# A change to a kernel

A Trainium2 kernel in raw Bass. Each change is traced through the code before it is run; then its result is given, and at the end why.

## The inputs

From the reference program:

~~~python
D_MODEL = 1024
BATCH = 1
SEQ = 1024
DEPTH = 2
N_A_LAYERS = DEPTH // 2
N_B_LAYERS = DEPTH - N_A_LAYERS
M_HEADS = 4
M_V_DIM = D_MODEL // M_HEADS
M_QK_DIM = M_V_DIM // 2
M_CHUNK = 128
GATE_CAP = 15.0
M_IN_DIM = 2 * M_HEADS * M_QK_DIM + 2 * D_MODEL + 2 * M_HEADS
A_HEADS = 16
A_KV_HEADS = 4
A_GROUP = A_HEADS // A_KV_HEADS
A_HEAD_DIM = 64
WINDOW = 128
ROPE_DIM = A_HEAD_DIM // 4
ROPE_THETA = 500000.0
D_FF = 4 * D_MODEL
DEEPNORM_ALPHA = (2 * DEPTH) ** 0.25
DEEPNORM_BETA = (8 * DEPTH) ** -0.25
LN_EPS = 1e-5
RMS_EPS = 1e-6
N_MOD = 6
kernel_name = "yoco_mlstm_swa_sink_hybrid"
F32 = jnp.float32
_drawn_inputs = setup_inputs
def setup_inputs(seed: int = 0) -> dict:
    key = jax.random.key(seed)
    ks = jax.random.split(key, 24)
    nrm = jax.random.normal
    D = D_MODEL
    kv_dim = A_KV_HEADS * A_HEAD_DIM
    x = nrm(ks[0], (BATCH, SEQ, D), F32)
    c = nrm(ks[1], (BATCH, D), F32)
    offsets = jax.random.randint(ks[2], (BATCH, 1), 0, 1024, dtype=jnp.int32)
    positions = offsets + jnp.arange(SEQ, dtype=jnp.int32)[None, :]
    ada_w = nrm(ks[3], (DEPTH, D, N_MOD * D), F32) * (0.1 * D ** -0.5)
    ada_b = nrm(ks[4], (DEPTH, N_MOD * D), F32) * 0.01
    kv_ada_w = nrm(ks[5], (D, 2 * D), F32) * (0.1 * D ** -0.5)
    kv_ada_b = nrm(ks[6], (2 * D,), F32) * 0.01
    a_w_in = nrm(ks[7], (N_A_LAYERS, D, M_IN_DIM), F32) * D ** -0.5
    b_i = nrm(ks[8], (N_A_LAYERS, M_HEADS), F32) * 0.01
    b_f = jnp.linspace(3.0, 6.0, M_HEADS, dtype=F32)[None, :] + nrm(ks[9], (N_A_LAYERS, M_HEADS), F32) * 0.01
    a_b_gates = jnp.concatenate([b_i, b_f], axis=-1)
    a_norm_w = 1.0 + 0.02 * nrm(ks[10], (N_A_LAYERS, D), F32)
    a_w_out = nrm(ks[11], (N_A_LAYERS, D, D), F32) * (D ** -0.5 * DEEPNORM_BETA)
    w_k = nrm(ks[12], (D, kv_dim), F32) * D ** -0.5
    w_v = nrm(ks[13], (D, kv_dim), F32) * (D ** -0.5 * DEEPNORM_BETA)
    w_kv = jnp.concatenate([w_k, w_v], axis=-1)
    b_w_q = nrm(ks[14], (N_B_LAYERS, D, A_HEADS * A_HEAD_DIM), F32) * D ** -0.5
    b_sinks = nrm(ks[15], (N_B_LAYERS, A_HEADS), F32) * 0.5
    b_w_o = nrm(ks[16], (N_B_LAYERS, A_HEADS * A_HEAD_DIM, D), F32) * ((A_HEADS * A_HEAD_DIM) ** -0.5 * DEEPNORM_BETA)
    mlp_w_up = nrm(ks[17], (DEPTH, D, D_FF), F32) * D ** -0.5
    mlp_w_down = nrm(ks[18], (DEPTH, D_FF, D), F32) * (D_FF ** -0.5 * DEEPNORM_BETA)
    ln_g = 1.0 + 0.02 * nrm(ks[19], (2 * DEPTH, D), F32)
    ln_b = 0.02 * nrm(ks[20], (2 * DEPTH, D), F32)
    return {"x": x, "c": c, "positions": positions, "ada_w": ada_w, "ada_b": ada_b,
            "kv_ada_w": kv_ada_w, "kv_ada_b": kv_ada_b, "a_w_in": a_w_in, "a_b_gates": a_b_gates,
            "a_norm_w": a_norm_w, "a_w_out": a_w_out, "w_kv": w_kv, "b_w_q": b_w_q,
            "b_sinks": b_sinks, "b_w_o": b_w_o, "mlp_w_up": mlp_w_up, "mlp_w_down": mlp_w_down,
            "ln_g": ln_g, "ln_b": ln_b}
def setup_inputs(seed=0):
    import zlib
    import numpy as np
    out = dict(_drawn_inputs(seed))
    spreads = {}
    factors = {'ada_b': 4.497,
     'kv_ada_w': 4.989,
     'kv_ada_b': 30.505,
     'a_norm_w': 26.567,
     'b_sinks': 38.656}
    for name, (base, spread) in spreads.items():
        noise = np.random.default_rng([zlib.crc32(name.encode()), seed]).standard_normal(out[name].shape)
        drawn = base * np.exp(spread * noise) if base else spread * noise
        out[name] = __import__('jax').numpy.asarray(drawn.astype(out[name].dtype))
    for name, factor in factors.items():
        out[name] = (out[name] * factor).astype(out[name].dtype)
    return out
~~~

## The kernel

This version passes the check below. Parts that the changes do not touch are left out, as marked.

~~~python
import math
from contextlib import ExitStack
import numpy as np
import concourse.bass as bass
from concourse import mybir
F32 = mybir.dt.float32
F32R = mybir.dt.float32r
I32 = mybir.dt.int32
ALU = mybir.AluOpType
ACT = mybir.ActivationFunctionType
P = 128
S = 1024
D = 1024
DFF = 4 * D
T = S // P
K = D // P
HALF = 512
H = 4
DV = D // H
HC = H * T
AH = 16
UNITS = AH // 4 * T
HD = 64
GROUP = 4
# ... lines 25 to 35 left out
SC_M0, SH_M0, G_M0, SH_F0, SC_F0, G_F0, SH_KV, SC_KV, SH_M1, SC_M1, G_M1, SH_F1, SC_F1, G_F1 = range(14)
NVEC = 14
W_QK, W_V, W_O, W_OUT, W_MLP0 = 0, 8, 16, 24, 32
# ... lines 39 to 41 left out
W_OP = W_Q + 8
# ... lines 43 to 45 left out
RING = 3
# ... lines 47 to 64 left out
    before = [x for x in range(w) if slot_of(x) == slot_of(w)]
# ... lines 66 to 138 left out
ENGINES, FIRST = group_engines()
# ... lines 140 to 160 left out
TR_HS, TR_LN0, TR_KV, TR_Q, TR_LN2 = (T * i for i in range(5))
LAG = 2
def build(nc, stream, early, xt, x, consts, out):
    ctx = ExitStack()
    def sb(name, shape, dt=F32, where=ctx):
        return where.enter_context(nc.sbuf_tensor(name, shape, dt))
    def sem(name):
        return ctx.enter_context(nc.semaphore(name))
    with ctx:
        resid = sb("resid", [P, T, H * (DV + 1)])
# ... lines 171 to 184 left out
        ident = sb("ident", [P, P])
# ... lines 186 to 188 left out
        stats = sb("stats", [P, 2, 12])
# ... lines 190 to 192 left out
        nmr = sb("nmr", [P, 2, 1])
        sumsq, factor, mean = stats[:, 1, 4:4 + H], stats[:, 1, 0:H], stats[:, 0, H:2 * H]
        with ExitStack() as a:
            cstate = sb("cstate", [P, H, DV + 1], where=a)
        gate_row = sb("gate_row", [P, H * (DV + 1)])
        with ExitStack() as a:
            negm = sb("negm", [HC, P], where=a)
# ... lines 200 to 205 stand in the diff
            sinks = sb("sinks", [P, AH], where=a)
            posi = sb("posi", [P, T], I32, where=a)
# ... lines 208 to 218 stand in the diff
        lnrows = sb("lnrows", [P, 2, D])
        sb("pad", [P, 8])
        with ExitStack() as a:
            qk = sb("qk", [P, T, D], where=a)
        with ExitStack() as a:
            hhi = sb("hhi", [P, 4, S], F32R, where=a)
            with ExitStack() as b:
                h_whole = sb("h_whole", [P, 4, S], where=b)
            hlo = sb("hlo", [P, 4, S], F32R, where=a)
        with ExitStack() as a:
            kt = sb("kt", [P, 2, S], where=a)
            vv = sb("vv", [P, T, 4 * HD], where=a)
            probs = sb("probs", [P, 3, GROUP, 2 * P], where=a)
            mask = sb("mask", [P, 2 * P], where=a)
            rtmp = sb("rtmp", [P, 2, 8, ROT], where=a)
            att = sb("att", [P, 3, 6, GROUP], where=a)
        aux = sb("aux", [P, 8 * D])
# ... lines 236 to 241 stand in the diff
        early_sum = sem("early_sum")
        loads_used = sem("loads_used")
        scaled = sem("scaled")
        hi_ready = sem("hi_ready")
        released = sem("released")
        group_done = sem("group_done")
        act_evac = sem("act_evac")
# ... lines 249 to 253 left out
        pool_step = sem("pool_step")
        sum_done = sem("sum_done")
        sum_read = sem("sum_read")
        gate_m = sem("gate_m")
        u_made = sem("u_made")
        u_hi = sem("u_hi")
        u_ready = sem("u_ready")
# ... lines 261 to 268 stand in the diff
        num_done = sem("num_done")
        ss_ready = sem("ss_ready")
        ms_ready = sem("ms_ready")
        rms_ready = sem("rms_ready")
        f_ready = sem("f_ready")
        hs_ready = sem("hs_ready")
        state_done = sem("state_done")
        c_updated = sem("c_updated")
# ... lines 277 to 321 left out
            def mark(self, ins):
                ins.then_inc(self.sem, 1)
                self.n += 1
                self.eng.wait_ge(self.sem, self.n)
        def wait_evac(eng, g, i=0, per=0):
# ... lines 327 to 329 left out
            count, s = (ACT_BEFORE, act_evac) if ENGINES[before] == "A" else (DVE_BEFORE, dve_evac)
            eng.wait_ge(s, count[before] + 1 + per * i)
        def o_group(nh, t):
            return FIRST["o0"] + t if nh == 0 else FIRST["o1a" if t < 2 else "o1b"] + t - (0 if t < 2 else 2)
        def half_group(name, t):
            return FIRST[name + "a"] + t if t < 4 else FIRST[name + "b"] + t - 4
        def kv_group(t):
            return FIRST["kva"] + t if t < 3 else FIRST["kvb"] + t - 3
# ... lines 338 to 344 stand in the diff
                SIDE.append(("q", (n + 3) // 2))
            if n % 2 == 0 and n >= 4:
                SIDE.append(("o", (n - 4) // 2))
        SIDE.append(("o", UNITS // 2 - 1))
        def loaded(eng, n, i=0, per=0):
            eng.wait_ge(stage_loaded[n % 2], 16 * (n // 2 + 1) + 8 * per * i)
        block = ctx.enter_context(nc.Block())
        @block.sync
        def _(sp):
# ... lines 354 to 356 left out
            for k in range(K):
                sp.dma_start(resid[:, k, 0:S], xt[k]).then_inc(xt_in, 16)
# ... lines 359 to 363 left out
                    sp.dma_start(stage[:, b, :], stream[2 * i + b]).then_inc(stage_loaded[b], 16)
            for t in range(T):
                sp.wait_ge(final_ready, t + 1)
                sp.dma_start(out[t * P:(t + 1) * P, :], resid[:, t, 0:D]).then_inc(stored, 16)
            sp.wait_ge(stored, 16 * T)
        @block.gpsimd
# ... lines 370 to 379 stand in the diff
            pool.wait_ge(state_done, H * (T - 1))
            for t in range(T):
                pool.dma_start(resid[:, t, 0:D], x[t * P:(t + 1) * P, :]).then_inc(x_in, 16)
            def load_rows(j):
                for r, src in enumerate(("ln_g", "ln_b")):
                    pool.dma_start(lnrows[:, r, :], consts[src][j].partition_broadcast(P)).then_inc(rows_in, 16)
# ... lines 386 to 395 left out
            def spill(t):
                pool.wait_ge(xhat_ready, T + t + 1)
                pool.dma_start(resid_dram[t], resid[:, t, 0:D]).then_inc(spilled, 16)
            pool.wait_ge(hs_ready, H * T)
            pool.dma_start(sinks[:], consts["sinks"].partition_broadcast(P)).then_inc(rope_in, 16)
            pool.dma_start(posi[:], consts["positions"]).then_inc(rope_in, 16)
            pool.dma_start(turns[:, 0, :], consts["inv_freq"].partition_broadcast(P)).then_inc(rope_in, 16)
# ... lines 403 to 414 left out
            for t in range(T):
                pool.wait_ge(side_t, SIDE.index(("o", 2 * t + 1)) + 1)
                pool.dma_start(resid[:, t, 0:D], resid_dram[t]).then_inc(resid_in, 16)
# ... lines 418 to 430 left out
        def _(act):
            for dst, name in ((ident[:], "ident"), (mods[:], "mod_bias"), (fcols[:], "fcols"),
                              (pair_sum[:], "pair_sum"), (gw[:], "gate_w")):
                act.dma_start(dst, consts[name]).then_inc(consts_in, 16)
            act.dma_start(gt[:, 0, :], consts["gate_b"].partition_broadcast(P)).then_inc(consts_in, 16)
            act.wait_ge(c_in, 16)
            act.activation(cs[:, 1, :], cs[:, 0, :], ACT.Exp, scale=-1.0).then_inc(gate_e, 1)
            act.wait_ge(consts_in, 96)
            act.activation(gws[:, :, 0:8], gw[:], ACT.Copy).then_inc(gate_e, 1)
            def split(n, w, i=0, per=0):
# ... lines 441 to 450 left out
                act.activation(whi[:, slot_of(w), :], stage[:, n % 2, :], ACT.Copy).then_inc(hi_ready, 1)
            def splits(*blocks):
                for w in blocks:
                    split(NUMBER["w", w], w)
            def first_u(half):
                cut = slice(half * HALF, (half + 1) * HALF)
                for k in range(K):
                    act.wait_ge(u_made, K * half + k + 1)
                    act.activation(uhi[:, k, cut], resid[:, k, cut], ACT.Copy).then_inc(u_hi, 1)
# ... lines 460 to 463 left out
            def evac_qk(n):
                for half in range(2):
                    g = FIRST["qk"] + 2 * n + half
                    act.wait_ge(group_done, g + 1)
                    act.activation(qk[:, 4 * half:4 * half + 4, n * P:(n + 1) * P],
                                   ps[:, g % RING, :].rearrange("p (c t) -> p c t", c=4), ACT.Copy,
                                   scale=1.0 if n < H else 1.0 / math.sqrt(P)).then_inc(act_evac, 1)
# ... lines 471 to 473 left out
            act.activation(scratch[0:16], ps[0:16, X:X + 2, :], ACT.Copy).then_inc(gate_e, 1)
            evac_qk(1)
            act.wait_ge(gate_v, 3)
            act.activation(gt[:, 2, :], gt[:, 1, :], ACT.Tanh, scale=1.0 / CAP).then_inc(gate_e, 1)
            act.wait_ge(gate_v, 4)
            act.activation(gt[:, 2, 0:HC], gt[:, 1, HC:2 * HC], ACT.Exp, scale=-1.0).then_inc(gate_e, 1)
            act.wait_ge(gate_v, 5)
            act.activation(gt[:, 3, 0:HC], gt[:, 2, HC:2 * HC], ACT.Ln).then_inc(gate_e, 1)
            splits(7)
            evac_qk(2)
            splits(8)
            evac_qk(3)
            splits(9)
            evac_qk(4)
            splits(10)
            row = scratch[0:HC].rearrange("p a (b n) -> p (a b) n", n=P)
            act.wait_ge(gate_v, 10)
            act.activation(winter[:], row[:, 4, :], ACT.Exp, scale=-1.0, bias=m_prev_col)
            act.activation(row[:, 5, :], row[:, 3, :], ACT.Exp, bias=negm[:, P - 1:P])
            act.activation(row[:, 6, :], row[:, 7, :], ACT.Exp, scale=-1.0).then_inc(gate_e, 1)
# ... lines 494 to 500 stand in the diff
                    act.wait_ge(gated, T * nh + t - 1)
# ... lines 502 to 534 stand in the diff
                act.wait_ge(tr_done, 2 * (event + t) + 1)
                for k in range(4):
                    last = act.activation(u_whole[:, k, cut], ps[:, X + 2 * (t % 2), k * P:(k + 1) * P],
                                          ACT.Identity, scale=mul[:, k:k + 1],
                                          bias=0.0 if add is None else add[:, k:k + 1])
                last.then_inc(tr_taken[0], 1)
                for j in range(2):
                    act.wait_ge(tr_taken[j], event + t + 1)
                    act.activation(uhi[:, 4 * j:4 * j + 4, cut], u_whole[:, 4 * j:4 * j + 4, cut],
                                   ACT.Copy).then_inc(ut_hi, 1)
            def make_gate_row(g):
                for half in range(2):
                    act.wait_ge(group_done, g + half + 1)
                    act.activation(gate_row[:, half * HALF:(half + 1) * HALF], ps[:, (g + half) % RING, :],
                                   ACT.Identity, bias=ones[:, 0:1]).then_inc(act_evac, 1)
            def make_xhat(ln, t):
                act.wait_ge(ln_ready, T * ln + t + 1)
                act.activation(resid[:, t, 0:D], resid[:, t, 0:D], ACT.Identity,
                               scale=rstd[:, t % 2, :], bias=nmr[:, t % 2, :]).then_inc(xhat_ready, 1)
# ... lines 554 to 577 left out
            def mlp_up(first, w0, load0, h0, i=0, per=0):
                for u in range(8):
# ... lines 580 to 582 left out
                    act.activation(h_whole[:, f, cut], ps[:, (first + u) % RING, :], ACT.Relu).then_inc(act_evac, 1)
                    act.wait_ge(relu_sq, h0 + u + 1 + 8 * i)
                    act.activation(hhi[:, f, cut], h_whole[:, f, cut], ACT.Copy).then_inc(h_hi, 1)
# ... lines 586 to 603 left out
            def evac_kt(t):
                act.wait_ge(kt_done, t + 1)
                act.activation(kt[:, :, t * P:(t + 1) * P],
                               ps[:, M, 0:2 * P].rearrange("p (m n) -> p m n", m=2), ACT.Copy).then_inc(kt_evac, 1)
# ... lines 608 to 618 left out
            def take_q(pair):
                m = pair % 2
                act.wait_ge(side_t, SIDE.index(("q", pair)) + 1)
                if pair >= 2:
                    act.wait_ge(scores, pair - 1)
                act.activation(acc[:, m * HALF:(m + 1) * HALF], ps[:, X + 3, :], ACT.Copy,
                               scale=1.0 / math.sqrt(HD)).then_inc(q_taken, 1)
            def exps(n):
                lo, small = P if n < 4 else 0, att[:, n % 3]
                act.wait_ge(max_ready, n + 1)
                for g in range(GROUP):
                    act.activation(probs[:, n % 3, g, lo:], probs[:, n % 3, g, lo:], ACT.Exp,
                                   bias=small[:, 1, g:g + 1], accum_out=small[:, 2, g:g + 1])
                act.activation(small[:, 4, :], small[:, 3, :], ACT.Exp).then_inc(exp_ready, 1)
# ... lines 633 to 639 left out
            def out_hi(pair):
                b, m = pair // 2, pair % 2
                act.wait_ge(side_t, SIDE.index(("o", pair)) + 1)
                act.activation(uhi[:, 4 * m:4 * m + 4, b * P:(b + 1) * P],
                               ps[:, X + 3, :].rearrange("p (k n) -> p k n", k=4), ACT.Copy).then_inc(at_hi, 1)
# ... lines 645 to 678 left out
        def _(v):
# ... lines 680 to 695 left out
            def adas(vec, ks=range(K)):
                for k in ks:
                    if k == 0 and vec:
                        v.wait_ge(sum_done, vec)
                    ada(NUMBER["ada", vec, k], k)
            def take_mod(vec, i=0):
                v.wait_ge(sum_done, vec + 1 + i)
                dst = mods[:, vec + i, :]
                v.tensor_tensor(dst, ps[:, M, 0:K], dst, ALU.add).then_inc(sum_read, 1)
            def scale(n, w, i=0, per=0):
                if is_scaled(w):
                    loaded(v, n, i, per)
                    src = stage[:, n % 2, :]
                    gate = gate_row[:, 0:D]
                    if W_OUT <= w < W_MLP0 or W_OP <= w < W_MLP1:
                        nh = (w - W_OUT if w < W_MLP0 else w - W_OP) // 4
                        src = src.rearrange("p (k n) -> p k n", k=2)
                        gate = gate[:, nh * HALF:(nh + 1) * HALF].unsqueeze(1).to_broadcast([P, 2, HALF])
                    v.tensor_tensor(src, src, gate, ALU.mult).then_inc(scaled, 1)
# ... lines 715 to 718 left out
            def preps(*blocks):
                for w in blocks:
                    scale(NUMBER["w", w], w)
                    low(NUMBER["w", w], w)
            def modulation(j, sc, sh, ln=None, inv=1.0):
                v.wait_ge(sum_read, max(sc, sh) + 1)
# ... lines 725 to 745 left out
            for vec, total in ((SC_M0, acc[:]), (SH_M0, gate_row[:, 0:D])):
                for k in range(K):
                    g, part = 2 * vec + k // 4, slice(k % 4 * D, (k % 4 + 1) * D)
# ... lines 749 to 757 left out
            v.wait_ge(gate_e, 2)
            v.tensor_tensor(gws[:, :, 8:16], gw[:], fr(gws[:, :, 0:8]), ALU.subtract).then_inc(gate_v, 1)
# ... lines 760 to 768 left out
            v.tensor_tensor(gt[:, 1, :].rearrange("p (g t) -> p g t", t=T),
                            ps[:, M, 0:T * 8].rearrange("p (t g) -> p g t", g=8),
                            gt[:, 0, :].rearrange("p (g t) -> p g t", t=T), ALU.add).then_inc(gate_v, 1)
            v.wait_ge(gate_e, 4)
            v.tensor_scalar(gt[:, 1, :], gt[:, 2, :], CAP, None, ALU.mult).then_inc(gate_v, 1)
            v.wait_ge(gate_e, 5)
            e, e1, rest, log = gt[:, 2, 0:HC], gt[:, 2, HC:2 * HC], gt[:, 3, HC:2 * HC], gt[:, 3, 0:HC]
            v.tensor_scalar(e1, e, 1.0, None, ALU.add).then_inc(gate_v, 1)
            v.wait_ge(gate_v, 5)
            step.mark(v.tensor_scalar(rest, e1, -1.0, None, ALU.add))
            step.mark(v.tensor_tensor(rest, e, rest, ALU.subtract))
            v.wait_ge(gate_e, 6)
# ... lines 781 to 783 left out
            v.tensor_scalar(gt[:, 1, HC:2 * HC], log, -1.0, None, ALU.mult).then_inc(gate_v, 1)
# ... lines 785 to 791 left out
            v.tensor_tensor_scan(row[:, 4, :], row[:, 3, :], row[:, 3, :], MASKED, ALU.max,
                                 ALU.max).then_inc(gate_v, 1)
# ... lines 794 to 800 left out
            for h in range(H):
                part = slice(h * T, (h + 1) * T)
# ... lines 803 to 805 left out
            v.tensor_copy(m_prev.rearrange("p (h t) -> p h t", t=T)[:, :, 1:T],
                          m_row.rearrange("p (h t) -> p h t", t=T)[:, :, 0:T - 1]).then_inc(gate_v, 1)
# ... lines 808 to 810 left out
            step.mark(v.tensor_copy(m_prev_col, ps[0:HC, M, 0:1]))
            step.mark(v.tensor_scalar(row[:, 4, :], row[:, 4, :], m_prev_col, None, ALU.max))
            v.tensor_scalar(negm[:], row[:, 4, :], -1.0, None, ALU.mult).then_inc(gate_v, 1)
            v.tensor_tensor(row[:, 7, :], row[:, 2, :], row[:, 4, :], ALU.add).then_inc(gate_v, 1)
            preps(10)
            adas(G_M0, range(4, K))
            v.memset(cstate[:], 0.0)
            v.wait_ge(gate_m, 6)
            v.tensor_copy(cols[:], ps[:, M, 0:5 * HC].rearrange("p (a n) -> p a n", a=5)).then_inc(gate_v, 1)
            v.memset(resid[:].rearrange("p t (h n) -> p t h n", h=H)[:, :, :, DV:DV + 1], 1.0)
            preps(11, 12, 13)
            take_mod(G_M0)
            def evac_v(nh, t):
                g = FIRST["v"] + T * nh + t
# ... lines 825 to 830 stand in the diff
                    preps(14, 15)
                evac_v(0, t)
            for t in range(T):
                evac_v(1, t)
                adas(SC_F0, range(t, t + 1))
                if t == 0:
# ... lines 837 to 882 stand in the diff
            preps(22, 23)
            def diagonal(vec):
                v.wait_ge(sum_read, vec + 1)
                for k in range(K):
                    last = v.tensor_scalar(acc[:, k * P:(k + 1) * P], ident[:], mods[:, vec, k:k + 1], None,
                                           ALU.mult)
                last.then_inc(diag_ready, 1)
            def gate_row_made(name):
                v.wait_ge(act_evac, ACT_BEFORE[FIRST[name] + 2])
            def take_u(event, t, mul, add):
                cut = slice(t * P, (t + 1) * P)
                v.wait_ge(tr_done, 2 * (event + t) + 2)
                for k in range(4):
                    src = ps[:, X + 2 * (t % 2) + 1, k * P:(k + 1) * P]
# ... lines 897 to 902 left out
            def make_lo(event, t):
                for j in range(2):
                    v.wait_ge(ut_hi, 2 * (event + t) + j + 1)
# ... lines 906 to 924 left out
            def norm(ln, t):
# ... lines 926 to 931 left out
                v.bn_aggr(moments[:, j, :], stats[:, j, :]).then_inc(moments_ready, 1)
            def add_out(g, t, nh, alpha):
                v.wait_ge(group_done, g + 1)
                dst = resid[:, t, nh * HALF:(nh + 1) * HALF]
# ... lines 936 to 976 left out
            def affine(ln, t):
                v.wait_ge(rows_ready, ln + 1)
                step.mark(v.tensor_tensor(resid[:, t, 0:D], resid[:, t, 0:D], lnrows[:, 0, :], ALU.mult))
                v.tensor_tensor(resid[:, t, 0:D], resid[:, t, 0:D], lnrows[:, 1, :], ALU.add).then_inc(h_written, 1)
            def affine_turned(ln, event, t):
                v.wait_ge(tr_done, 2 * (event + t) + 2)
                affine(ln, t)
            def mlp_chunk(first, w0, load0, h0, i=0, per=0, with_ada=False, tail=None, residual=None):
                for u in range(8):
# ... lines 986 to 989 left out
                    v.wait_ge(act_evac, ACT_BEFORE[first + u] + 1 + 8 * i)
# ... lines 991 to 1000 left out
                for d in range(16):
                    t, nh = d // 2, d % 2
# ... lines 1003 to 1008 left out
                    dst = resid[:, t, nh * HALF:(nh + 1) * HALF]
# ... lines 1010 to 1044 left out
            def rotate(src, dst, heads, t):
                def table(a, n):
                    return rope[:, t, a:a + n].unsqueeze(1).to_broadcast([P, heads, n])
                part = rtmp[:, :, 0:heads, :]
# ... lines 1049 to 1053 left out
            def finish_rotation(dst, heads):
                part = rtmp[:, :, 0:heads, :]
                v.tensor_tensor(dst[:, :, 0:ROT], part[:, 0], part[:, 1], ALU.add).then_inc(roped, 1)
            for t in range(T):
# ... lines 1058 to 1063 left out
                src = ps[:, g % RING, :].rearrange("p (h d) -> p h d", d=HD)
                if t >= 2:
                    v.wait_ge(kt_done, t - 1)
                dst = probs[:, t % 2, 0, :].rearrange("p (h d) -> p h d", d=HD)
# ... lines 1068 to 1081 left out
            for nh in range(2):
                for t in range(T):
# ... lines 1084 to 1088 left out
                    dst = resid[:, t, nh * HALF:(nh + 1) * HALF].rearrange("p (h d) -> p h d", d=HD)
# ... lines 1090 to 1094 left out
            def maxima(n):
# ... lines 1096 to 1100 left out
                for g in range(GROUP):
                    bank, at = 2 * (n % 2) + g // 2, g % 2 * 2 * P
# ... lines 1103 to 1114 left out
            def take_out(n):
                b, u = n // 4, n % 4
                v.wait_ge(pv_done, n + 1)
                dst = resid[:, b, u * GROUP * HD:(u + 1) * GROUP * HD].rearrange("p (g d) -> p g d", g=GROUP)
# ... lines 1119 to 1121 left out
            def out_lo(pair):
                b, m = pair // 2, pair % 2
                cut = slice(b * P, (b + 1) * P)
                v.wait_ge(at_hi, pair + 1)
# ... lines 1126 to 1183 left out
        def _(pe):
# ... lines 1185 to 1190 left out
            def sum_vector(vec, i=0, load=None, per=0):
                total = gate_row if vec == SH_M0 else acc
                if vec <= SH_M0:
                    pe.wait_ge(early_sum, K * (vec + 1))
                else:
                    pe.wait_ge(loads_used, (NUMBER["ada", vec, K - 1] if load is None else load) + 1 + per * i)
                if vec:
                    pe.wait_ge(sum_read, vec + i)
                for k in range(K):
                    last = pe.matmul(ps[:, M, k:k + 1], total[:, k * P:(k + 1) * P], ones[:, 0:1], start=True,
                                     stop=True)
                last.then_inc(sum_done, 1)
# ... lines 1203 to 1211 left out
            def by_token(g, w0, t, part=(0, 1, 2, 3)):
                for j in part:
                    w = w0 + j
                    if t == 0:
                        need(w)
                    if j == 0:
                        wait_evac(pe, g)
                    s = slot_of(w)
                    for kk in range(2):
                        k = 2 * j + kk
                        cut, col = slice(t * P, (t + 1) * P), slice(kk * HALF, (kk + 1) * HALF)
                        last = product(ps[:, g % RING, :], uhi[:, k, cut], ulo[:, k, cut], whi[:, s, col],
                                       wlo[:, s, col], start=(j == 0 and kk == 0), stop=(j == 3 and kk == 1))
                    if t == T - 1 and j < 3:
                        last.then_inc(released, 1)
                if part[-1] == 3:
                    last.then_inc(group_done, 1)
            def last_two(g, w0):
                for n in range(2):
                    wait_evac(pe, g + n)
                for j in range(4):
                    s = slot_of(w0 + j)
                    for n in range(2):
                        cut = slice((T - 2 + n) * P, (T - 1 + n) * P)
                        for kk in range(2):
                            k, col = 2 * j + kk, slice(kk * HALF, (kk + 1) * HALF)
                            last = product(ps[:, (g + n) % RING, :], uhi[:, k, cut], ulo[:, k, cut], whi[:, s, col],
                                           wlo[:, s, col], start=(j == 0 and kk == 0), stop=(j == 3 and kk == 1))
                        if j == 3:
# ... lines 1241 to 1254 stand in the diff
            sum_vector(SC_M0)
            sum_vector(SH_M0)
            def qk_head(n):
                need(n)
                for half in range(2):
                    g = FIRST["qk"] + 2 * n + half
                    wait_evac(pe, g)
                    cut = slice(half * HALF, (half + 1) * HALF)
# ... lines 1263 to 1271 left out
            pe.wait_ge(gate_v, 2)
# ... lines 1273 to 1280 left out
            pe.wait_ge(gate_e, 3)
            pe.wait_ge(sum_read, 2)
# ... lines 1283 to 1287 left out
            pe.wait_ge(gate_v, 6)
# ... lines 1289 to 1293 left out
            pe.wait_ge(gate_v, 7)
# ... lines 1295 to 1299 left out
            pe.wait_ge(gate_v, 8)
            pe.matmul(ps[0:HC, M, 0:1], gt[0:1, 2, HC:2 * HC], ones[0:1, 0:1], start=True,
                      stop=True).then_inc(gate_m, 1)
            qk_head(5)
            pe.wait_ge(gate_e, 7)
            for j, src in enumerate((row[:, 3, :], winter[:], row[:, 5, :], row[:, 6, :])):
                pe.transpose(ps[:, M, j * HC:(j + 1) * HC], src, ident[0:HC, 0:HC])
            pe.matmul(ps[:, M, 4 * HC:5 * HC], winter[:, P - 1:P].to_broadcast([HC, P]), ident[0:HC, 0:HC],
                      start=True, stop=True).then_inc(gate_m, 1)
            for n in (6, 7):
# ... lines 1310 to 1369 stand in the diff
                    by_token(o_group(1, t), W_O + 4, t)
                elif t == T - 2:
                    last_two(o_group(1, t), W_O + 4)
                if t == 1:
# ... lines 1374 to 1386 stand in the diff
            def second_half(name, gate, n, w0, ln, event):
                for t in range(T):
                    g = half_group(name, t)
                    by_token(g, w0, t)
                    if t == 3:
                        build_row(FIRST[gate], n)
                    if t >= LAG:
                        normed(event, ln, t - LAG)
            second_half("out1", "gf0", 2, W_OUT + 4, 0, TR_LN0)
            def mlp_chunk(first, w0, load0, h0, i=0, per=0, with_ada=False, tail=None, head=None):
# ... lines 1397 to 1412 left out
                for d in range(16):
                    t, nh = d // 2, d % 2
# ... lines 1415 to 1434 left out
            def k_transposed(t):
# ... lines 1436 to 1438 left out
                else:
                    pe.wait_ge(sum_read, NVEC)
# ... lines 1441 to 1468 left out
            def side_turn(event):
                kind, pair = event
# ... lines 1471 to 1473 left out
                if kind == "o":
                    pe.wait_ge(out_ready, 2 * pair + 2)
# ... lines 1476 to 1485 left out
            def make_scores(pair):
                b, m = pair // 2, pair % 2
                lo = P if b == 0 else 0
                pe.wait_ge(q_taken, pair + 1)
                if pair:
                    pe.wait_ge(max_ready, 2 * pair)
                for g in range(GROUP):
                    for r in range(2):
                        part = slice(r * HD, (r + 1) * HD)
                        bank, at = 2 * r + g // 2, g % 2 * 2 * P
# ... lines 1496 to 1542 left out
def arrange(inputs):
    f = {k: np.asarray(a) for k, a in inputs.items()}
    ada = [f["ada_w"][0].reshape(K, P, 6, D), f["kv_ada_w"].reshape(K, P, 2, D), f["ada_w"][1].reshape(K, P, 6, D)]
    bias = [f["ada_b"][0].reshape(6, D), f["kv_ada_b"].reshape(2, D), f["ada_b"][1].reshape(6, D)]
    where = [(0, 1), (0, 0), (0, 2), (0, 3), (0, 4), (0, 5), (1, 0), (1, 1), (2, 0), (2, 1), (2, 2), (2, 3), (2, 4),
# ... lines 1548 to 1602 left out
~~~

## The check

Each version is built for the chip and then run in the instruction-level simulator with its race detector on. The run must end, and the outputs must be finite and agree with the reference within bounds. A version can fail by a data race, a semaphore race, a deadlock, NaN or inf, wrong values, a read of memory that it has not written, or a refusal by the build. The simulator fills memory that was never written with NaN and refuses most reads of bytes that still belong to an earlier tile. The race detector takes semaphore waits and drains, with what follows from them, as order. Queue order serves between TensorE's matmuls and transposes, except in the row-tile case below; on another engine it does not order a compute instruction's write after an earlier compute instruction's read, whatever the distance. It also counts as data races, when nothing orders them, two engines on one PSUM bank and 32-partition quadrant, reads included; two matmuls from different row tiles of one tiling mode into one bank and quadrant; and two Pool instructions in which different Q7 cores both read or both write the same 16 partitions, the cores being counted from each operand's start partition. A wait on an engine's compute instruction covers its earlier compute instructions. Most reads of SBUF or PSUM bytes last written under another tensor's name are refused, padding included.

## Change 1, to the kernel above

~~~diff
--- before.py
+++ after.py
@@ -200,6 +200,8 @@
             winter = sb("winter", [HC, P], where=a)
             cols = sb("cols", [P, 5, HC], where=a)
         with ExitStack() as a:
+            squares = sb("squares", [P, DV], where=a)
+        with ExitStack() as a:
             rope = sb("rope", [P, T, 2 * ROT], where=a)
             angle = sb("angle", [P, T, RH], where=a)
             turns = sb("turns", [P, T, RH], where=a)
@@ -208,11 +210,12 @@
         small = sb("small", [P, 416])
         with ExitStack() as a:
             dmat = sb("dmat", [P, H, P], where=a)
-            smat = sb("smat", [P, H, P], where=a)
-            ktok = sb("ktok", [P, H, P], where=a)
-            gw = sb("gw", [P, K, 8], where=a)
-            gws = sb("gws", [P, K, 16], F32R, where=a)
-            gt = sb("gt", [P, 4, 2 * HC], where=a)
+            ktok = sb("ktok", [P, 2, H, P], where=a)
+            with ExitStack() as b:
+                gw = sb("gw", [P, K, 8], where=b)
+                gws = sb("gws", [P, K, 16], F32R, where=b)
+                gt = sb("gt", [P, 4, 2 * HC], where=b)
+            decay_rows = sb("decay_rows", [P, H * P], where=a)
         m_prev_col = gt[0:HC, 3, 0:1]
         with ExitStack() as a:
             probst = sb("probst", [P, 2, 2, HALF], where=a)
@@ -236,6 +239,7 @@
         ps = ctx.enter_context(nc.psum_tensor("ps", [P, 8, HALF], F32))
         M = RING
         X = RING + 1
+        rows_dram = nc.dram_tensor("rows_dram", (2, HC, P), F32, kind="Internal").ap()
         resid_dram = nc.dram_tensor("resid_dram", (T, P, D), F32, kind="Internal").ap()
         stage_loaded = [sem("stage_loaded0"), sem("stage_loaded1")]
         early_in = [sem(f"early_in{g}") for g in range(4)]
@@ -261,8 +265,14 @@
         gate_e = sem("gate_e")
         gate_v = sem("gate_v")
         diag_ready = sem("diag_ready")
-        mix = sem("mix")
         d_ready = sem("d_ready")
+        rows_out = sem("rows_out")
+        negm_in = sem("negm_in")
+        winter_in = sem("winter_in")
+        s_made = sem("s_made")
+        q_weighted = sem("q_weighted")
+        k_turned = sem("k_turned")
+        raw_ready = sem("raw_ready")
         d_masked = sem("d_masked")
         s_ready = sem("s_ready")
         ktok_ready = sem("ktok_ready")
@@ -338,7 +348,7 @@
         def gate_tanh(nh, t):
             if nh == 0:
                 return scratch[:, t % 2, :]
-            return (dmat if t % 2 == 0 else smat)[:].rearrange("p h n -> p (h n)")
+            return (dmat[:] if t % 2 == 0 else ktok[:, 1]).rearrange("p h n -> p (h n)")
         SIDE = [("q", 0), ("q", 1)]
         for n in range(UNITS + 1):
             if n % 2 == 1 and (n + 3) // 2 < UNITS // 2:
@@ -370,10 +380,28 @@
         def _(pool):
             step = Steps(pool, pool_step)
             step.mark(pool.memset(neghalf[:], -0.5))
-            for c in range(T):
+            pool.wait_ge(gate_v, 11)
+            pool.wait_ge(gate_e, 7)
+            for w, src in enumerate((negm, winter)):
+                pool.dma_start(rows_dram[w], src[:]).then_inc(rows_out, 16)
+            pool.wait_ge(rows_out, 32)
+            def chunk_rows(w, c, dst, landed):
+                src = rows_dram[w].rearrange("(h t) n -> t h n", t=T)[c]
+                pool.dma_start(dst, src.partition_broadcast(P)).then_inc(landed, 16)
+            def prepare(c):
+                if c:
+                    pool.wait_ge(q_weighted, c)
+                chunk_rows(1, c, decay_rows[:].rearrange("p (h n) -> p h n", h=H), winter_in)
+                if c:
+                    pool.wait_ge(s_ready, c)
+                chunk_rows(0, c, dmat[:], negm_in)
                 pool.wait_ge(d_ready, c + 1)
                 pool.affine_select(out=dmat[:], in_=dmat[:], compare_op=ALU.is_ge, fill=0.0, base=0,
                                    pattern=[[0, H], [1, P]], channel_multiplier=-1).then_inc(d_masked, 1)
+            prepare(0)
+            for c in range(T):
+                if c + 1 < T:
+                    prepare(c + 1)
                 pool.wait_ge(ms_ready, c + 1)
                 pool.tensor_tensor(mean, mean, neghalf[:], ALU.pow).then_inc(rms_ready, 1)
             pool.wait_ge(num_done, H * T)
@@ -494,7 +522,28 @@
             for n, w in ((5, 11), (6, 12), (7, 13)):
                 evac_qk(n)
                 splits(w)
-            splits(14, 15, 16, 17, 18, 19)
+            splits(14, 15, 16, 17)
+            def decays(c):
+                act.wait_ge(negm_in, 16 * (c + 1))
+                for h in range(H):
+                    last = act.activation(dmat[:, h, :], dmat[:, h, :], ACT.Exp,
+                                          bias=cols[:, 0, h * T + c:h * T + c + 1])
+                last.then_inc(d_ready, 1)
+            def keys_by_token(c):
+                act.wait_ge(k_turned, c + 1)
+                if c >= 2:
+                    act.wait_ge(state_done, H * (c - 1))
+                for h in range(H):
+                    last = act.activation(ktok[:, c % 2, h, :], ps[:, X + 1, h * P:(h + 1) * P], ACT.Copy,
+                                          scale=cols[:, 2, h * T + c:h * T + c + 1])
+                last.then_inc(ktok_ready, 1)
+            act.wait_ge(rows_out, 32)
+            decays(0)
+            keys_by_token(0)
+            splits(18, 19)
+            def head_out(c, h):
+                at = h % 2 * HALF + h // 2 * DV
+                return qk[:, c, at:at + DV]
             def evac_o(nh, t):
                 act.wait_ge(group_done, o_group(nh, t) + 1)
                 if t >= 2:
@@ -502,33 +551,22 @@
                 act.activation(gate_tanh(nh, t), ps[:, o_group(nh, t) % RING, :], ACT.Tanh,
                                scale=0.5).then_inc(act_evac, 1)
             for c in range(T):
-                act.wait_ge(mix, 4 * c + 1)
+                if c + 1 < T:
+                    decays(c + 1)
+                    keys_by_token(c + 1)
                 for h in range(H):
-                    last = act.activation(dmat[:, h, :], ps[:, X, h * P:(h + 1) * P], ACT.Exp,
-                                          bias=cols[:, 0, h * T + c:h * T + c + 1])
-                last.then_inc(d_ready, 1)
-                act.wait_ge(mix, 4 * c + 3)
-                for h in range(H):
-                    last = act.activation(ktok[:, h, :], ps[:, X + 2, h * P:(h + 1) * P], ACT.Copy,
-                                          scale=cols[:, 2, h * T + c:h * T + c + 1])
-                last.then_inc(ktok_ready, 1)
-                act.wait_ge(s_ready, 2 * c + 2)
-                for h in range(H):
-                    act.wait_ge(num_done, H * c + h + 1)
-                    if h >= 2:
-                        act.wait_ge(ss_ready, H * c + h - 1)
-                    act.activation(dmat[:, h % 2 * 2:h % 2 * 2 + 2, :],
-                                   ps[:, X + h, 0:DV].rearrange("p (a b) -> p a b", a=2), ACT.Square,
+                    act.wait_ge(raw_ready, 2 * c + h // 2 + 1)
+                    if H * c + h:
+                        act.wait_ge(ss_ready, H * c + h)
+                    act.activation(squares[:], head_out(c, h), ACT.Square,
                                    accum_out=sumsq[:, h:h + 1]).then_inc(ss_ready, 1)
                 act.wait_ge(f_ready, c + 1)
                 for h in range(H):
-                    act.activation(qk[:, c, h * DV:(h + 1) * DV], ps[:, X + h, 0:DV], ACT.Copy,
+                    act.activation(head_out(c, h), head_out(c, h), ACT.Copy,
                                    scale=factor[:, h:h + 1]).then_inc(hs_ready, 1)
-                if c:
-                    evac_o(0, c - 1)
-                else:
+                evac_o(0, c)
+                if c == 0:
                     splits(20, 21)
-            evac_o(0, T - 1)
             splits(22, 23)
             def make_u(event, t, mul, add):
                 cut = slice(t * P, (t + 1) * P)
@@ -825,6 +863,15 @@
                 v.wait_ge(group_done, g + 1)
                 dst = resid[:, t, :].rearrange("p (h n) -> p h n", h=H)[:, 2 * nh:2 * nh + 2, 0:DV]
                 v.tensor_copy(dst, ps[:, g % RING, :].rearrange("p (h n) -> p h n", h=2)).then_inc(dve_evac, 1)
+            def weigh(c):
+                v.wait_ge(winter_in, 16 * (c + 1))
+                v.wait_ge(s_made, c + 1)
+                v.tensor_tensor(qk[:, c, 0:H * P], decay_rows[:], qk[:, c, 0:H * P],
+                                ALU.mult).then_inc(q_weighted, 1)
+                v.wait_ge(d_masked, c + 1)
+                v.wait_ge(k_turned, c + 1)
+                v.tensor_tensor(qk[:, c, H * P:2 * H * P], ps[:, X, :],
+                                dmat[:].rearrange("p h n -> p (h n)"), ALU.mult).then_inc(s_ready, 1)
             for t in range(T):
                 adas(SH_F0, range(t, t + 1))
                 if t == T - 1:
@@ -837,46 +884,61 @@
                     take_mod(SH_F0)
                 if t in (1, 2):
                     preps(15 + t)
-            preps(18, 19)
+                if t == 4:
+                    weigh(0)
+            def two_heads(t, pair):
+                return qk[:, t, :].rearrange("p (a b n) -> p a b n", a=2, b=2)[:, :, pair, :]
             def apply_gate(nh, t):
                 e = gate_tanh(nh, t)
                 v.wait_ge(act_evac, ACT_BEFORE[o_group(nh, t)] + 1)
                 v.wait_ge(hs_ready, H * (t + 1))
-                part = qk[:, t, nh * HALF:(nh + 1) * HALF]
+                part = two_heads(t, nh)
+                e = e.rearrange("p (h n) -> p h n", h=2)
                 v.scalar_tensor_tensor(part, e, 1.0, part, ALU.add, ALU.mult).then_inc(gated, 1)
+            preps(18, 19)
+            take_mod(SC_F0)
+            r = stats[:, 0, 0:H]
+            def take_raw(c, pair):
+                v.wait_ge(num_done, H * c + 2 * pair + 2)
+                v.tensor_copy(r[:, 2 * pair:2 * pair + 2], ps[:, X + 2:X + 4, DV])
+                v.tensor_copy(two_heads(c, pair), ps[:, X + 2:X + 4, 0:DV]).then_inc(raw_ready, 1)
+            def update(c, h):
+                if c < T - 1:
+                    v.wait_ge(state_done, H * c + h + 1)
+                    v.scalar_tensor_tensor(cstate[:, h, :], cstate[:, h, :],
+                                           cols[:, 4, h * T + c:h * T + c + 1],
+                                           ps[:, M, 0:DV + 1], ALU.mult, ALU.add).then_inc(c_updated, 1)
             for c in range(T):
-                v.wait_ge(mix, 4 * c + 4)
-                v.tensor_tensor(qk[:, c, 0:H * P], ps[:, X + 3, :], qk[:, c, 0:H * P], ALU.mult).then_inc(s_ready, 1)
-                v.wait_ge(d_masked, c + 1)
-                v.tensor_tensor(smat[:].rearrange("p h n -> p (h n)"), ps[:, X + 1, :],
-                                dmat[:].rearrange("p h n -> p (h n)"), ALU.mult).then_inc(s_ready, 1)
-                if c == 0:
-                    take_mod(SC_F0)
+                if c + 1 < T:
+                    weigh(c + 1)
+                take_raw(c, 0)
                 if c == 4:
                     take_mod(G_F0)
-                adas((G_F0, SH_KV)[c // 4], range(2 * (c % 4), 2 * (c % 4) + 2))
-                r = stats[:, 0, 0:H]
-                v.wait_ge(ss_ready, H * (c + 1))
-                step.mark(v.tensor_copy(r, ps[:, X:X + H, DV]))
+                update(c, 0)
+                more = range(2 * (c % 4), 2 * (c % 4) + 2)
+                adas((G_F0, SH_KV)[c // 4], more[0:1])
+                if c == 0:
+                    preps(20)
+                else:
+                    apply_gate(0, c - 1)
+                take_raw(c, 1)
+                update(c, 1)
+                v.wait_ge(raw_ready, 2 * c + 2)
                 step.mark(v.scalar_tensor_tensor(r, r, -1.0, r, ALU.mult, ALU.max))
                 step.mark(v.tensor_tensor(r, r, cols[:, 3, :].rearrange("p (h t) -> p h t", t=T)[:, :, c],
                                           ALU.max))
                 step.mark(v.reciprocal(r, r))
+                v.wait_ge(ss_ready, H * (c + 1))
                 step.mark(v.tensor_tensor(mean, sumsq, r, ALU.mult))
                 step.mark(v.tensor_tensor(mean, mean, r, ALU.mult))
                 v.tensor_scalar(mean, mean, 1.0 / DV, RMS_EPS, ALU.mult, ALU.add).then_inc(ms_ready, 1)
+                update(c, 2)
                 v.wait_ge(rms_ready, c + 1)
                 v.tensor_tensor(factor, mean, r, ALU.mult).then_inc(f_ready, 1)
-                if c:
-                    apply_gate(0, c - 1)
-                else:
-                    preps(20, 21)
-                if c < T - 1:
-                    for h in range(H):
-                        v.wait_ge(state_done, H * c + h + 1)
-                        v.scalar_tensor_tensor(cstate[:, h, :], cstate[:, h, :],
-                                               cols[:, 4, h * T + c:h * T + c + 1],
-                                               ps[:, X + h, 0:DV + 1], ALU.mult, ALU.add).then_inc(c_updated, 1)
+                if c == 0:
+                    preps(21)
+                adas((G_F0, SH_KV)[c // 4], more[1:2])
+                update(c, 3)
             take_mod(SH_KV)
             apply_gate(0, T - 1)
             step.mark(v.tensor_scalar(fcols[:, 6, :], fcols[:, 6, :], 0.5, None, ALU.mult))
@@ -1241,14 +1303,14 @@
                             last.then_inc(group_done, 1)
                     if j < 3:
                         last.then_inc(released, 1)
-            def transpose_tile(event, t, src):
+            def transpose_tile(event, t, src, by_pairs=False):
                 for j in range(2):
                     n = 2 * (event + t) + j
                     if n >= 4:
                         pe.wait_ge(tr_taken[j], n // 2 - 1)
                     for k in range(4):
-                        last = pe.transpose(ps[:, X + n % 4, k * P:(k + 1) * P],
-                                            src[:, (4 * j + k) * P:(4 * j + k + 1) * P], ident[:])
+                        at = k // 2 * HALF + j * DV + k % 2 * P if by_pairs else (4 * j + k) * P
+                        last = pe.transpose(ps[:, X + n % 4, k * P:(k + 1) * P], src[:, at:at + P], ident[:])
                     last.then_inc(tr_done, 1)
             pe.wait_ge(consts_in, 96)
             pe.wait_ge(gate_v, 1)
@@ -1310,60 +1372,74 @@
                 qk_head(n)
             pe.wait_ge(gate_v, 11)
             sum_vector(G_M0)
+            def scores_and_keys(c):
+                if c:
+                    pe.wait_ge(s_ready, c)
+                else:
+                    pe.wait_ge(act_evac, 16)
+                for h in range(H):
+                    last = pe.matmul(ps[:, X, h * P:(h + 1) * P], qk[:, c, (H + h) * P:(H + h + 1) * P],
+                                     qk[:, c, h * P:(h + 1) * P], start=True, stop=True)
+                last.then_inc(s_made, 1)
+                if c:
+                    pe.wait_ge(ktok_ready, c)
+                for h in range(H):
+                    last = pe.transpose(ps[:, X + 1, h * P:(h + 1) * P], qk[:, c, (H + h) * P:(H + h + 1) * P],
+                                        ident[:])
+                last.then_inc(k_turned, 1)
             for nh in range(2):
                 for t in range(T):
                     g = FIRST["v"] + T * nh + t
                     by_token(g, W_V + 4 * nh, t)
                     if nh == 1 and t == 0:
                         sum_vector(SH_F0)
-            def chunk_rows(c, dst, src):
-                for h in range(H):
-                    r = h * T + c
-                    last = pe.matmul(ps[:, dst, h * P:(h + 1) * P], ident[0:HC, r:r + 1].to_broadcast([HC, P]),
-                                     src[:], start=True, stop=True)
-                last.then_inc(mix, 1)
-            pe.wait_ge(act_evac, 16)
+                    if nh == 1 and t == 2:
+                        scores_and_keys(0)
             pe.wait_ge(dve_evac, 16)
+            sum_vector(SC_F0)
+            def numerators(c, pair):
+                pe.wait_ge(s_ready, c + 1)
+                n = 2 * c + pair
+                if n:
+                    pe.wait_ge(raw_ready, n)
+                for h in (2 * pair, 2 * pair + 1):
+                    val = resid[:, c, h * (DV + 1):(h + 1) * (DV + 1)]
+                    last = pe.matmul(ps[:, X + 2 + h % 2, 0:DV + 1], qk[:, c, (H + h) * P:(H + h + 1) * P], val,
+                                     start=True, stop=(c == 0))
+                    if c:
+                        pe.wait_ge(c_updated, H * (c - 1) + h + 1)
+                        last = pe.matmul(ps[:, X + 2 + h % 2, 0:DV + 1], qk[:, c, h * P:(h + 1) * P],
+                                         cstate[:, h, :], start=False, stop=True)
+                    last.then_inc(num_done, 1)
+            def state(c, h):
+                if c < T - 1:
+                    pe.wait_ge(ktok_ready, c + 1)
+                    if H * c + h:
+                        pe.wait_ge(c_updated, H * c + h)
+                    val = resid[:, c, h * (DV + 1):(h + 1) * (DV + 1)]
+                    pe.matmul(ps[:, M, 0:DV + 1], ktok[:, c % 2, h, :], val, start=True,
+                              stop=True).then_inc(state_done, 1)
             for c in range(T):
-                if c:
-                    pe.wait_ge(c_updated, H * (c - 1) + 1)
-                chunk_rows(c, X, negm)
-                if c:
-                    pe.wait_ge(c_updated, H * (c - 1) + 2)
-                for h in range(H):
-                    last = pe.matmul(ps[:, X + 1, h * P:(h + 1) * P], qk[:, c, (H + h) * P:(H + h + 1) * P],
-                                     qk[:, c, h * P:(h + 1) * P], start=True, stop=True)
-                last.then_inc(mix, 1)
-                if c:
-                    pe.wait_ge(c_updated, H * (c - 1) + 3)
-                for h in range(H):
-                    last = pe.transpose(ps[:, X + 2, h * P:(h + 1) * P], qk[:, c, (H + h) * P:(H + h + 1) * P],
-                                        ident[:])
-                last.then_inc(mix, 1)
-                if c:
+                if c + 1 < T:
+                    scores_and_keys(c + 1)
+                numerators(c, 0)
+                if c == 4:
                     pe.wait_ge(c_updated, H * c)
-                chunk_rows(c, X + 3, winter)
-                if c in (0, 4):
-                    sum_vector((SC_F0, G_F0)[c // 4])
-                if c:
-                    by_token(FIRST["o0"] + c - 1, W_O, c - 1, part=(0, 1))
-                pe.wait_ge(s_ready, 2 * c + 2)
-                pe.wait_ge(ktok_ready, c + 1)
-                for h in range(H):
-                    val = resid[:, c, h * (DV + 1):(h + 1) * (DV + 1)]
-                    pe.matmul(ps[:, X + h, 0:DV + 1], smat[:, h, :], val, start=True, stop=False)
-                    pe.matmul(ps[:, X + h, 0:DV + 1], qk[:, c, h * P:(h + 1) * P], cstate[:, h, :], start=False,
-                              stop=True).then_inc(num_done, 1)
-                if c:
-                    by_token(FIRST["o0"] + c - 1, W_O, c - 1, part=(2, 3))
-                if c < T - 1:
-                    for h in range(H):
-                        pe.wait_ge(hs_ready, H * c + h + 1)
-                        val = resid[:, c, h * (DV + 1):(h + 1) * (DV + 1)]
-                        pe.matmul(ps[:, X + h, 0:DV + 1], ktok[:, h, :], val, start=True,
-                                  stop=True).then_inc(state_done, 1)
+                    sum_vector(G_F0)
+                by_token(FIRST["o0"] + c, W_O, c, part=(0, 1))
+                if c == 0:
+                    pe.wait_ge(sum_read, SC_F0 + 1)
+                if c == 4:
+                    pe.wait_ge(sum_read, G_F0 + 1)
+                state(c, 0)
+                numerators(c, 1)
+                state(c, 1)
+                by_token(FIRST["o0"] + c, W_O, c, part=(2,))
+                state(c, 2)
+                by_token(FIRST["o0"] + c, W_O, c, part=(3,))
+                state(c, 3)
+            pe.wait_ge(c_updated, H * (T - 1))
             sum_vector(SH_KV)
-            by_token(FIRST["o0"] + T - 1, W_O, T - 1)
             pe.wait_ge(hs_ready, H * T)
             for t in range(T):
                 if t < T - 2:
@@ -1374,13 +1450,13 @@
                     build_row(FIRST["gm0"], 1)
                 if t >= 1:
                     pe.wait_ge(gated, T + t)
-                    transpose_tile(TR_HS, t - 1, qk[:, t - 1, :])
+                    transpose_tile(TR_HS, t - 1, qk[:, t - 1, :], by_pairs=True)
             for t in range(T):
                 pe.wait_ge(ut_ready, 2 * (TR_HS + t) + 2)
                 by_token(FIRST["out0"] + t, W_OUT, t)
                 if t == 0:
                     pe.wait_ge(gated, 2 * T)
-                    transpose_tile(TR_HS, T - 1, qk[:, T - 1, :])
+                    transpose_tile(TR_HS, T - 1, qk[:, T - 1, :], by_pairs=True)
             def normed(event, ln, t):
                 pe.wait_ge(xhat_ready, T * ln + t + 1)
                 transpose_tile(event, t, resid[:, t, :])
~~~

### Trace

1. Hunks in order.
 - SBUF: `squares` shares the area of `negm`, `winter`, `cols`. `smat` goes, `ktok` gets two buffers, and `decay_rows` lies over `gw`, `gws`, `gt`.
 - DRAM `rows_dram` is new. Semaphore `mix` goes; `rows_out`, `negm_in`, `winter_in`, `s_made`, `q_weighted`, `k_turned`, `raw_ready` come.
 - `gate_tanh` uses `ktok[:, 1]` for odd t.
 - Pool writes rows to DRAM, broadcasts them back, and masks one chunk ahead.
 - ACT: `decays`, `keys_by_token`, squares from `qk` via `head_out`; `splits` are regrouped.
 - DVE: `weigh`, `take_raw`, `update`, and a new order of `adas`, `preps(20)`, `preps(21)`.
 - PE: `scores_and_keys` into X and X+1, `numerators` into X+2 and X+3, `state` into M, `transpose_tile` with `by_pairs`.

2. Space. `gw` 256 B + `gws` 512 B + `gt` 1024 B = 1792 B, against 2048 B for `decay_rows`. The area is dmat 2048 + ktok 4096 + 2048 = 8192 B, equal to `probst` (2·2·512·4 = 8192 B). `squares` is 1024 B, exactly `negm` 512 + `winter` 512, so `cols` is not covered. No growth of note.

3. Does `decay_rows` overwrite live `gt`? Pool runs `pool.wait_ge(gate_v, 11)` and `pool.wait_ge(gate_e, 7)`. The last printed readers of `m_prev_col` are the DVE `row[:, 4, :]` max, before `negm` and `row[:, 7, :]`, and ACT's `winter` exponent, before gate_e 7. The `cols` copy is increment 11, behind `gate_m` 6. Both waits cover them.

4. Does `squares` destroy rows still being copied? ACT passes `act.wait_ge(rows_out, 32)`, two DMAs of 16 each, before its first square. PE's transpose of `winter` precedes gate_m 6, hence gate_v 11, hence the DMA. Ordered.

5. Pool rows. `rows_dram[w].rearrange("(h t) n -> t h n")[c]` picks rows h·8+c, the old `r = h * T + c`, broadcast to [128, 4, 128]. The readback follows `pool.wait_ge(rows_out, 32)`, which meets the Trainium skill's DMA page: only the full semaphore count means landed data. For c=1 the decay rows wait for q_weighted 1 and `dmat` waits for s_ready 1, both after DVE's reads. For c=7 the values are 7. Closed.

6. `ktok`. `keys_by_token(2)` waits for state_done 4, the end of state(0,3); c=7 waits for 24, the end of state(5,3), the last PE read of buffer 1. The tanh in `ktok[:, 1]` follows f_ready 8, which DVE gives only after ss_ready 32, itself later on ACT than keys_by_token(7). Covered.

7. PSUM. X is rewritten after s_ready c, X+1 after ktok_ready c. `weigh` also waits for k_turned, so PE is not in that work when DVE reads. X+2/X+3 are reused after raw_ready n. In M, state(0,1) waits for c_updated 1; at c=4 the sum waits for c_updated 16 and the next state waits for sum_read. Operands are PSUM or SBUF on PE, ACT and DVE, with one PSUM tensor input per DVE instruction. Legal.

8. First trip of DVE, in queue order:
 - `weigh(1)`: needs s_made 2, d_masked 2, k_turned 2. PE, ACT (`decays(1)`) and Pool (`prepare(1)`) give these first, without ms_ready 1.
 - `take_raw(0, 0)`: num_done 2, gives raw_ready 1.
 - `update(0, 0)`: state_done 1.
 - `adas(G_F0, 0)`.
 - `preps(20)`: `scale(...)`, then `low(NUMBER["w", 20], 20)`.
 - only afterwards `take_raw(0, 1)`, which gives raw_ready 2, and later f_ready 1.

9. PE up to there: by_token for o0, t=0, parts 0 and 1, needs blocks 16 and 17, then state(0,0) needs c_updated 0, so state_done 1 arrives. Those blocks were split by ACT and prepared by DVE earlier. No stop before `preps(20)`.

10. What does `low(20)` need? The body of `low` is left out. The roles are visible: ACT writes the high part with `act.activation(whi[:, slot_of(w), :], stage[:, n % 2, :], ACT.Copy).then_inc(hi_ready, 1)`, and the low part is the remainder, as in the printed `v.tensor_tensor(gws[:, :, 8:16], gw[:], fr(gws[:, :, 0:8]), ALU.subtract)` behind `v.wait_ge(gate_e, 2)`. The remainder of block 20 requires ACT's rounded block 20, so DVE must wait for its hi_ready.

11. When does ACT split block 20? In its c=0 trip: decays(1), keys_by_token(1), then four squares. Heads 0 and 1 need raw_ready 1. Head 2 runs `act.wait_ge(raw_ready, 2 * c + h // 2 + 1)`, value 2. Then `act.wait_ge(f_ready, 1)`, the factor copies, `evac_o(0, 0)`, and only then `splits(20, 21)`. No other printed call splits 20.

12. Cycle: DVE sits in `low(20)` for ACT's split of 20. ACT sits at head 2 for raw_ready 2. Its only source for c=0 is DVE's `take_raw(0, 1)`, behind `preps(20)`. Before the change `preps(20, 21)` stood after f_ready, so ACT could pass. Queues run in order, so neither engine can go around, on any schedule.

13. A second place: the stream of loads. The old DVE order was G0, G1, 20, 21; the new one is G0, 20, 21, G1, and no hunk alters the stream. `sum_vector` compares `loads_used` with a load number, so uses are counted in stream order over two stage buffers. G1's buffer would be reused early or never freed, depending on SP's waits, which are left out. The stop in step 12 comes before this matters.

14. Remaining places. `two_heads` and `head_out` agree: head h at (h%2)·512 + (h//2)·256; `by_pairs` reads the same offsets for j and k. For head 2 that is 256, matching pair 1, a=0. The layout is consistent.

15. Ranking: the wait cycle in step 12 is certain if `low` waits for the high part, as the arithmetic demands; the stage order fault lies later. The forecast is that ACT, DVE, and then PE and Pool stop in chunk 0 for ever.

Verdict before the run: it deadlocks (chance of passing: 4 in 100).

### Result

The version deadlocked.

~~~text
DeadlockException: Deadlock detected!
simulate(): machine quiescent with 29 timeline(s) still parked — deadlock:
  core 0 I-12996: parked on SemWait { wait: SyncWait { sync_type: semaphore, id: 107, ant_name: Some("loads_used"), wait_mode: sem_ge_reg, wait_value: None, wait_reg: Some("SP_tmp_72") }, receive_overhead_ns: 0 }
  core 0 I-129: parked on SemWait { wait: SyncWait { sync_type: semaphore, id: 141, ant_name: Some("ms_ready"), wait_mode: sem_ge_imm, wait_value: Some(1), wait_reg: None }, receive_overhead_ns: 35 }
  core 0 I-2473: parked on SemWait { wait: SyncWait { sync_type: semaphore, id: 109, ant_name: Some("hi_ready"), wait_mode: sem_ge_imm, wait_value: Some(21), wait_reg: None }, receive_overhead_ns: 7 }
  core 0 I-607: parked on SemWait { wait: SyncWait { sync_type: semaphore, id: 135, ant_name: Some("raw_ready"), wait_mode: sem_ge_imm, wait_value: Some(2), wait_reg: None }, receive_overhead_ns: 4 }
[cut]
~~~

## Trying a fix

Step 12's cycle: `hi_ready` 21 parks DVE in `preps(20)`, `raw_ready` 2 parks ACT. Move both preparations after f_ready, behind G1, also keeping step 13's likely load order. Separately, `take_raw(7, 0)` can overwrite `r` beneath chunk 6's factor read; waiting on `f_ready` orders it.

~~~diff
--- before.py
+++ after.py
@@ -900,4 +900,6 @@
             r = stats[:, 0, 0:H]
             def take_raw(c, pair):
+                if c:
+                    v.wait_ge(f_ready, c)
                 v.wait_ge(num_done, H * c + 2 * pair + 2)
                 v.tensor_copy(r[:, 2 * pair:2 * pair + 2], ps[:, X + 2:X + 4, DV])
@@ -918,7 +920,5 @@
                 more = range(2 * (c % 4), 2 * (c % 4) + 2)
                 adas((G_F0, SH_KV)[c // 4], more[0:1])
-                if c == 0:
-                    preps(20)
-                else:
+                if c:
                     apply_gate(0, c - 1)
                 take_raw(c, 1)
@@ -936,7 +936,7 @@
                 v.wait_ge(rms_ready, c + 1)
                 v.tensor_tensor(factor, mean, r, ALU.mult).then_inc(f_ready, 1)
+                adas((G_F0, SH_KV)[c // 4], more[1:2])
                 if c == 0:
-                    preps(21)
-                adas((G_F0, SH_KV)[c // 4], more[1:2])
+                    preps(20, 21)
                 update(c, 3)
             take_mod(SH_KV)
~~~

ACT now receives raw_ready 2 and f_ready 1 before DVE needs block 20. Its `evac_o(0, 0)` needs PE's part 3, which follows state(0,2) and needs only c_updated 2, so `splits(20, 21)` is reached. The added wait for f_ready c concerns an increment DVE issued in the preceding trip and cannot close a cycle. SBUF is unchanged. Left-out bodies of `ada` and `low`, and a race hidden behind the stop, remain the risk. Chance of passing: 77 in 100.

The patched version passed the check.

The pass confirms that the cycle is gone. It proves neither the `f_ready` wait nor the load order singly, and the patched version was not run on a chip. The patch cures the fault, giving up early preparation of block 20. Step 13's order still rests on left-out lines. In the forecast, "needs only c_updated 2" is too narrow: `state` also has `pe.wait_ge(ktok_ready, c + 1)`. ACT could instead split block 20 before its head loop, with G1 used earlier; this also rests on left-out lines.

## Why change 1 failed

The deciding rule comes from the code and the message: an engine passes no unmet wait in its own program. The Trainium skill's architecture overview gives each engine one instruction stream with semaphores alone between them, so a chip would hang too (not run). Before the change `preps(20, 21)` stood after the factor, which let ACT through, and the copy into `r` followed `v.wait_ge(ss_ready, H * (c + 1))`.

The trace in hindsight. The forecast of a deadlock was right, and by the true cause. Steps 10 to 12 decided it. Step 10 inferred the wait inside `low`, whose body is left out; the parked `hi_ready` settles it. Step 13's doubt stays open: the order G0, 20, 21, G1 was recounted correctly, but SP's waits are left out and no run isolates it. The patched version uses G0, G1, 20, 21 again. The trace never asked whether the write of `r` in `take_raw` is ordered after the factor's read of `r`, on the same engine. In the failing version the last chunk has no `weigh` to carry that order, so a race there is likely (no run tested it alone).

To carry over. When a wait on one engine is moved ahead of a hand-off that another engine awaits, find where the increment for that wait is issued, here with ACT's half of the same block, and what the issuing engine must receive first. Check as well that the new order of uses still matches the order of the shared load stream.
